# A change to a kernel

A Trainium2 kernel in Tile. Each change is traced through the code before it is run; then its result is given, and at the end why.

## The inputs

From the reference program:

~~~python
D_MODEL = 1024
BATCH = 1
SEQ = 2048
DEPTH = 1
D_MIX = D_MODEL
D_CONV = D_MIX // 2
CONV_GROUPS = 8
CONV_GROUP_DIM = D_CONV // CONV_GROUPS
CONV_K_MIX = 3
DN_HEADS = 4
DN_HEAD_DIM = (D_MIX - D_CONV) // DN_HEADS
DN_QK = DN_HEADS * DN_HEAD_DIM
DN_V = DN_HEADS * DN_HEAD_DIM
CONV_K_QKV = 4
CHUNK = 64
FFN_HIDDEN = ((8 * D_MODEL // 3 + 255) // 256) * 256
N_MOD = 6
EPS = 1e-6
P_IN = 3 * D_CONV + 2 * DN_QK + 2 * DN_V + 2 * DN_HEADS
kernel_name = 'hybrid_conv_deltanet_adaln_layer'
_drawn_inputs = setup_inputs
def setup_inputs(seed: int = 0) -> dict:
    key = jax.random.key(seed)
    ks = jax.random.split(key, 20)
    f32 = jnp.float32
    L, D = DEPTH, D_MODEL
    def normal(k, shape, scale):
        return jax.random.normal(k, shape, f32) * scale
    dt = jnp.exp(jax.random.uniform(ks[12], (L, DN_HEADS), f32) * (math.log(0.1) - math.log(0.001)) + math.log(0.001))
    return {
        'x': normal(ks[0], (BATCH, SEQ, D), 1.0),
        'c': normal(ks[1], (BATCH, D), 1.0),
        'w_ada': normal(ks[2], (L, D, N_MOD * D), 0.5 * D ** -0.5),
        'b_ada': normal(ks[3], (L, N_MOD * D), 0.02),
        'w_ada_final': normal(ks[4], (D, 2 * D), 0.5 * D ** -0.5),
        'b_ada_final': normal(ks[5], (2 * D,), 0.02),
        'g_norm_mix': 1.0 + normal(ks[6], (L, D), 0.1),
        'g_norm_ffn': 1.0 + normal(ks[7], (L, D), 0.1),
        'g_norm_final': 1.0 + normal(ks[8], (D,), 0.1),
        'w_in': normal(ks[9], (L, D, P_IN), D ** -0.5),
        'conv_w_mix': normal(ks[10], (L, CONV_K_MIX, D_CONV), CONV_K_MIX ** -0.5),
        'conv_w_qkv': normal(ks[11], (L, CONV_K_QKV, 2 * DN_QK + DN_V), CONV_K_QKV ** -0.5),
        'a_log': jnp.log(jax.random.uniform(ks[13], (L, DN_HEADS), f32, minval=1.0, maxval=16.0)),
        'dt_bias': dt + jnp.log(-jnp.expm1(-dt)),
        'g_conv_out': 1.0 + normal(ks[14], (L, D_CONV), 0.1),
        'g_dn_out': 1.0 + normal(ks[15], (L, DN_HEAD_DIM), 0.1),
        'w_out': normal(ks[16], (L, D_MIX, D), D_MIX ** -0.5),
        'w_gate_up': normal(ks[17], (L, D, 2 * FFN_HIDDEN), D ** -0.5),
        'w_down': normal(ks[18], (L, FFN_HIDDEN, D), FFN_HIDDEN ** -0.5),
    }
def setup_inputs(seed=0):
    import zlib
    import numpy as np
    out = dict(_drawn_inputs(seed))
    spreads = {}
    factors = {'a_log': 11.51,
     'g_conv_out': 3.069,
     'g_dn_out': 4.508,
     'g_norm_ffn': 2.769,
     'dt_bias': 2.739}
    for name, (base, spread) in spreads.items():
        noise = np.random.default_rng([zlib.crc32(name.encode()), seed]).standard_normal(out[name].shape)
        drawn = base * np.exp(spread * noise) if base else spread * noise
        out[name] = jnp.asarray(drawn.astype(out[name].dtype))
    for name, factor in factors.items():
        out[name] = (out[name] * factor).astype(out[name].dtype)
    return out
~~~

## The kernel

This version passes the check below. Parts that the changes do not touch are left out, as marked.

~~~python
from collections import defaultdict, deque
from contextlib import ExitStack
import numpy as np
import concourse.bass as bass
import concourse.bacc as bacc
import concourse.tile as tile
from concourse import mybir
from concourse.bass_utils import run_bass_kernel_spmd
from concourse._compat import with_exitstack
F32 = mybir.dt.float32
F32R = mybir.dt.float32r
AF = mybir.ActivationFunctionType
ALU = mybir.AluOpType
AX = mybir.AxisListType
PSUM = bass.MemoryType.PSUM
DRAM = bass.MemoryType.DRAM
P = 128
D = 1024
S = 2048
KD = D // P
DC = 512
NH = 4
FF = 2816
EPS = 1e-6
BLK = 512
NB = S // BLK
CH = BLK // P
BASE = 32
NBASE = P // BASE
LEVELS = (32,)
NF = FF // P
NCV, NLV, NCHN = 4, 6, 4
Q = 6
PRE = 3
KPS = 0, 2, 3, 1
POLL = -1
HALF = 1024
def constants():
    i = np.arange(P)
    r, c = i[:, None], i[None, :]
    parts = [r == c, r <= c, r > c, r // 64 == c // 64]
    for b in LEVELS:
        parts.append((r // (2 * b) == c // (2 * b)) & (r % (2 * b) < b) & (c % (2 * b) >= b))
    parts.append(r // BASE == np.arange(NBASE)[None, :])
    return np.ascontiguousarray(np.concatenate(parts, axis=1).astype(np.float32))
class Clock:
    AGAIN = {"EngineType.PE": 0.0, "EngineType.Pool": 0.14}
    COST = {"TensorTensor": (0.09, 1.05), "TensorScalarPtr": (0.14, 1.06), "TensorCopy": (0.08, 0.56),
            "Reciprocal": (0.08, 6.4), "TensorReduce": (0.08, 2.0), "StreamTranspose": (0.1, 1.05)}
    def __init__(self):
        self.pe, self.gaps, self.free_at = 0.0, defaultdict(lambda: [[0.0, 1e9]]), {}
        self.touched, self.used = defaultdict(list), defaultdict(float)
        self.slots, self.orders, self.begun = defaultdict(list), defaultdict(list), defaultdict(float)
        self.func, self.fast, self.pinned, self.kept = None, None, False, set()
# ... lines 55 to 70 left out
    def box(ap):
        dims, at = ap.ap, ap.offset
        if bass.MemoryType.DRAM in str(ap.space):
            return 0, 1, at, at + 1 + sum((n - 1) * abs(st) for st, n in dims)
        pitch, size = dims[0]
        p, f = divmod(at, pitch) if pitch else (0, at)
        return p, p + size if pitch else 128, f, f + 1 + sum((n - 1) * abs(st) for st, n in dims[1:])
    def ready(self, ap, write=False, eng=None):
        a, b, c, d = self.box(ap)
        return max([0.0] + [t + (0.2 if x != eng else self.AGAIN.get(eng, 0.1)) for (e, f, g, h), w, t, x in self.touched[ap.name]
                            if (w or write) and a < f and e < b and c < h and g < d])
    def touch(self, ap, write, end, eng):
        a, b, c, d = self.box(ap)
        rows = self.touched[ap.name]
        if write:
            rows[:] = [r for r in rows if not (a <= r[0][0] and r[0][1] <= b and c <= r[0][2] and r[0][3] <= d)]
        rows.append(((a, b, c, d), write, end, eng))
    def place(self, tensor):
        tag = getattr(tensor, "tag", None)
        if tag is None:
            return 0.0
        if tensor.name not in self.free_at:
            row, t = self.slots[tag], self.begun[tag]
            if len(row) >= tensor.tag_meta.bufs:
                old = row.pop(next((n for n, x in enumerate(row) if x not in self.kept), 0))
                t = max(t, self.used[old])
            row.append(tensor.name)
            self.free_at[tensor.name] = t
        return self.free_at[tensor.name]
    def next_free(self, name, n):
        tag = next((t for t in self.slots if t.startswith(name + "_")), None)
        row = [x for x in self.slots[tag] if x not in self.kept] if tag else []
        return max(self.used[x] for x in row[:n]) if len(row) >= 4 else 0.0
# ... lines 104 to 165 left out
    def skip(self, t):
        self.pe = max(self.pe, t)
    def order(self, eng, begin, i):
        if self.pinned:
            self.orders[eng].append((begin, len(self.orders[eng]), i))
    def pin(self, tc):
        edge = mybir.DependencyInfo(mybir.DependencyClass.NoSync, mybir.DependencyReason.DATA)
        for rows in self.orders.values():
            rows = [r[2] for r in sorted(rows, key=lambda r: r[:2])]
            for a, b in zip(rows, rows[1:]):
                tc.add_manual_dep(b, a.name, edge, reason="order")
@with_exitstack
def layer_kernel(ctx, tc, x, c, w_ada, b_ada, w_ada_final, b_ada_final, g_norm_mix, g_norm_ffn, g_norm_final,
# ... lines 179 to 182 left out
    w_ada, w_in, w_out, w_gate_up, w_down = w_ada[0], w_in[0], w_out[0], w_gate_up[0], w_down[0]
    mm = nc.tensor.matmul
    g0 = ctx.enter_context(tc.tile_pool(name="g0", bufs=1, side="left"))
    gr = ctx.enter_context(tc.tile_pool(name="gr", bufs=1, side="right"))
    wr = ctx.enter_context(tc.tile_pool(name="wr", bufs=4, side="left"))
    sp = ctx.enter_context(tc.tile_pool(name="sp", bufs=4, side="left"))
    wctx, rctx = ctx.enter_context(ExitStack()), ctx.enter_context(ExitStack())
    wc = wctx.enter_context(tc.tile_pool(name="wc", bufs=4, side="left"))
    dr = ctx.enter_context(tc.tile_pool(name="dr", bufs=1, space=DRAM))
    pd = ctx.enter_context(tc.tile_pool(name="pd", bufs=4, space=PSUM))
    pm = ctx.enter_context(tc.tile_pool(name="pm", bufs=4, space=PSUM))
    def dense_ps():
        return pd.tile([P, 512], F32, name="pd")
    def misc_ps():
        return pm.tile([P, 512], F32, name="pm")
    class Split:
        def __init__(self, ectx, lctx, right, small):
            self.right, self.small = right, small
            self.pr = ectx.enter_context(tc.tile_pool(name="pr", bufs=1, side="right"))
            self.pl = lctx.enter_context(tc.tile_pool(name="pl", bufs=1, side="left"))
            self.ps = lctx.enter_context(tc.tile_pool(name="ps", bufs=1, side="left"))
        def tile(self, shape, dtype, name, **kw):
            pool = self.pr if name in self.right else self.ps if name in self.small else self.pl
            return pool.tile(shape, dtype, name=name, **kw)
    def h4(t):
        return t.rearrange("p (a b) -> p a b", a=4)
    def bc(col, n):
        return col.unsqueeze(2).to_broadcast([P, col.shape[1], n])
    def bm(mat, a):
        return mat.unsqueeze(1).to_broadcast([P, a, mat.shape[1]])
# ... lines 213 to 216 left out
    FIRST_CHAINS = "head_chain", "diagonal_chain", "level_chain", "chunk_chain", "out_chain"
    def spawn(gen, delay=1):
        side.append([gen, delay, gen.__name__ not in FIRST_CHAINS])
        side.sort(key=lambda e: e[2])
    room = {}
    def take(tag, n):
        while room[tag] < n:
            yield POLL
        room[tag] -= n
    def take_now(tag, n):
        while room[tag] < n:
            tick(True)
        room[tag] -= n
    def give(tag, n):
        room[tag] += n
    def due(w, low):
        banks, w = (w[0], w[1:]) if isinstance(w[0], int) else (1, w)
        late, w = (w[0], w[1:]) if isinstance(w[0], float) else (0.3, w)
        return max([clock.next_free("pm", banks + low), *(clock.ready(t) for t in w)]) + late
    def tick(must=False):
# ... lines 237 to 255 left out
    def drain():
        while side:
            tick(True)
    def dmm(*args, **kw):
        mm(*args, **kw)
        count[0] += 1
        if count[0] % (Q // 2 if mixing[0] else Q) == 0:
            tick()
    crow = sp.tile([P, BLK], F32, name="ht", bufs=2)[:KD, :P]
    nc.scalar.dma_start(crow, c.rearrange("o (j p) -> (o j) p", p=P))
    ck = g0.tile([P, (4 + len(LEVELS)) * P + NBASE], F32, name="ck")
# ... lines 267 to 270 left out
    ones_r = g0.tile([P, P], F32R, name="ones_r")
    one = g0.tile([P, 1], F32, name="ss", bufs=4)
# ... lines 273 to 275 left out
    mhalf = g0.tile([P, CH], F32, name="mhalf")
    nc.vector.memset(mhalf, -0.5)
    epsc = g0.tile([P, 1], F32, name="epsc")
    nc.vector.memset(epsc, EPS)
    nc.gpsimd.memset(g0.tile([P, 32], F32, name="pad"), 0.0)
    nc.gpsimd.memset(gr.tile([P, 504], F32, name="pad"), 0.0)
    col = {}
    def columns(name, queue, rows):
        r0, n_all = 0, sum(cnt for _, _, cnt in rows)
        prow = sp.tile([P, BLK], F32, name="ht", bufs=2)[:n_all, :P]
        pc = g0.tile([P, n_all], F32, name=name)
        for n, ap, cnt in rows:
            queue.dma_start(prow[r0:r0 + cnt, :], ap)
            col[n] = pc[:, r0:r0 + cnt]
            r0 += cnt
        return prow, pc
    def turn(prow, pc):
        pt = misc_ps()
        n = pc.shape[1]
        nc.tensor.transpose(pt[:, :n], prow, ident[:n, :n])
        nc.scalar.copy(pc, pt[:, :n])
# ... lines 297 to 303 left out
    cs = g0.tile([P, KD], F32, name="cs")
# ... lines 305 to 307 left out
    lo_engines = deque()
    def raw_w(src, shape, name="wraw"):
        raw = wr.tile(shape, F32, name=name)
        nc.sync.dma_start(raw, src)
        return raw
    def split_w(raw, shape):
        hi = wc.tile(shape, F32R, name="whi")
        nc.scalar.copy(hi, raw)
        lo = wc.tile(shape, F32R, name="wlo")
        (lo_engines.popleft() if lo_engines else nc.vector).tensor_sub(lo, raw, hi.bitcast(F32))
        return hi, lo
    def col_strip(w, c0):
        shape = [P, KD, P]
        return split_w(raw_w(w[:, c0:c0 + P].rearrange("(k p) n -> p k n", p=P), shape), shape)
    def out_strip(n, kp):
        src = w_out[kp * 2 * P:(kp + 1) * 2 * P, n * 512:(n + 1) * 512].rearrange("(k p) n -> p k n", p=P)
        return split_w(raw_w(src, [P, 2, 512]), [P, 2, 512])
    rowv = {}
    def requests():
        for b in range(NB):
            for c0 in (2048, 1536, 2560, 3072):
                for h in range(NH):
                    yield col_strip, w_in, c0 + h * P
            for m in range(4):
                for c0 in (512, 1024, 0):
                    yield col_strip, w_in, c0 + m * P
            for n in range(2):
                for kp in KPS:
                    yield out_strip, n, kp
    reqs, ready, bg = requests(), deque(), deque()
    def fill(n):
        while len(ready) < n:
            r = next(reqs, None)
            if r is None:
                break
            ready.append(r[0](*r[1:]))
            if bg:
                try:
                    next(bg[0])
                except StopIteration:
                    bg.popleft()
    def next_w():
        fill(PRE + 1)
        return ready.popleft()
    def proj(ps, w, hh, hl, ks=range(KD)):
        wh, wl = w
        for k in ks:
            dmm(ps, wh[:, k, :], hh[:, k, :], start=(k == 0), stop=False)
            dmm(ps, wh[:, k, :], hl[:, k, :], start=False, stop=False)
            dmm(ps, wl[:, k, :], hh[:, k, :], start=False, stop=(k == KD - 1))
    temps = [wr, "wraw", 4]
    def temp(dtype=F32):
        return temps[0].tile([P, D], dtype, name=temps[1], bufs=temps[2])
    def mod_gen(w, c0, fin):
        acc = temp()
        clock.kept.add(acc.name)
        for k in range(KD):
            raw = temp()
            nc.sync.dma_start(raw, w[k * P:(k + 1) * P, c0:c0 + D])
            if k == 0:
                nc.vector.tensor_scalar_mul(acc, raw, cs[:, 0:1])
            else:
                nc.vector.scalar_tensor_tensor(acc, raw, cs[:, k:k + 1], acc, op0=ALU.mult, op1=ALU.add)
            yield
        yield from fin(acc)
        clock.kept.discard(acc.name)
    def settled(*tiles):
        yield
        yield
        while clock.pinned and due(tiles, 0) + 2 > clock.pe:
            yield
    def col_sums(acc, n):
        ps = dense_ps()
        for j in range(n):
            mm(ps[:, j * 16:(j + 1) * 16], acc[:, j * P:(j + 1) * P], ones[:, :16], start=True, stop=True)
        return ps[:, :n * 16].rearrange("p (j n) -> p j n", n=16)[:, :, 0]
    def to_col(acc, bias, t, gain=None):
        yield from settled(acc)
        nc.vector.tensor_add(t, col_sums(acc, KD), bias)
        if gain is not None:
            nc.vector.scalar_tensor_tensor(t, t, 1.0, gain, op0=ALU.add, op1=ALU.mult)
    def row_tile(t):
        return lambda ns, ps: nc.scalar.copy(t[:, ns], ps)
    def row_dram(t):
        def put(ns, ps):
            row = sp.tile([P, BLK], F32, name="ht", bufs=2)[0:1, :]
            nc.scalar.copy(row, ps[0:1, :])
            nc.sync.dma_start(t[:, ns], row)
        return put
    def to_row(acc, bias_row, put):
        brow = temp()[0:1, :]
        nc.sync.dma_start(brow, bias_row)
        nc.vector.tensor_add(acc[0:1, :], acc[0:1, :], brow)
        if mixing[0]:
            yield from settled(acc)
            for ns in (slice(n * 512, (n + 1) * 512) for n in range(2)):
                ps = misc_ps()
                mm(ps, ones, acc[:, ns], start=True, stop=True)
                put(ns, ps)
            return
# ... lines 408 to 411 left out
        for ns in halves:
            lo.append(sp.tile([P, BLK], F32R, name="ht", bufs=2))
# ... lines 414 to 420 left out
        clock.kept.discard(hi.name)
    def rms_scale(ss, n, n_el):
        nc.gpsimd.tensor_scalar(ss, ss, 1.0 / n_el, EPS, op0=ALU.mult, op1=ALU.add)
        nc.gpsimd.tensor_tensor(ss, ss, mhalf[:, :n], op=ALU.pow)
    def sum_squares(t):
        ss = g0.tile([P, 1], F32, name="ss", bufs=4)
        junk = sp.tile([P, D], mybir.dt.bfloat16, name="ht", bufs=2)
        nc.scalar.activation(junk, t, AF.Square, accum_out=ss)
        rms_scale(ss, 1, D)
        return ss
    def load_norm(src, pool, name):
        tiles = []
        for _ in load_norm_steps(src, pool, name, tiles):
            pass
        return tiles
    def load_norm_steps(src, pool, name, tiles):
        for i in range(CH):
            if i % 2 == 0:
                pair = pool.tile([P, 2, D], F32, name=name, bufs=2)
            xt = pair[:, i % 2, :]
            nc.sync.dma_start(xt, src[i])
            nc.scalar.activation(xt, xt, AF.Identity, scale=sum_squares(xt))
            tiles.append(xt)
            yield
    def transpose_k(tiles, k):
        ps = misc_ps()
        for i in range(CH):
            nc.tensor.transpose(ps[:, i * P:(i + 1) * P], tiles[i][:, k * P:(k + 1) * P], ident)
        return ps
    def scale_split(ps, k, gcol, scol, hh, hl):
        nc.scalar.activation(ps, ps, AF.Identity, scale=gcol[:, k:k + 1], bias=scol[:, k:k + 1])
        nc.scalar.copy(hh[:, k, :], ps)
        nc.vector.tensor_sub(hl[:, k, :], ps, hh[:, k, :].bitcast(F32))
    def transpose_split(tiles, gcol, scol, hh, hl):
        for k in range(KD):
            yield tuple(tiles)
            scale_split(transpose_k(tiles, k), k, gcol, scol, hh, hl)
    x1d = [dr.tile([P, D], F32, name=f"x1_{i}") for i in range(S // P)]
    gate_fd = dr.tile([1, D], F32, name="gate_fd")
    Gm, Sm, Gf, Sf = (g0.tile([P, KD], F32, name=n) for n in ("Gm", "Sm", "Gf", "Sf"))
    xTd = [dr.tile([KD, P, BLK], F32, name=f"xT{b}") for b in range(NB)]
    def second_norm(b):
        for i in range(CH):
# ... lines 464 to 467 left out
            for q in range(2):
# ... lines 469 to 472 left out
                t = sp.tile([P, BLK], F32, name="ht", bufs=2)
# ... lines 474 to 476 left out
    SUMS = ("A11", "A12", "S2", "S1", "S3", "S4", "A22")
    A = {}
    actx2 = ctx.enter_context(ExitStack())
    def split_k(hl, ks, t):
        hi, lo = (a[:, ks, :] for a in hl)
        nc.scalar.copy(hi, t)
        nc.vector.tensor_sub(lo, t, hi.bitcast(F32))
    def load_scaled(t, b, k):
        nc.sync.dma_start(t, xTd[b][k])
        nc.scalar.activation(t, t, AF.Identity, scale=Gf[:, k:k + 1], bias=Sf[:, k:k + 1])
    def first_sums(A):
        pool = actx2.enter_context(tc.tile_pool(name="pA", bufs=1, side="right", reuse_waits="tile"))
        def tiles(n):
            return [pool.tile([P, 4, BLK], F32R, name=n + e) for e in ("h", "l")]
        for n in SUMS[:-1]:
            A[n] = tiles(n)
        for k in range(4):
            t = pool.tile([P, 4, BLK], F32, name="A22" + "hl"[k % 2])
# ... lines 495 to 512 left out
    def last_sum(A):
        for q in range(2):
            t = temp().rearrange("p (k n) -> p k n", k=2)
            for k in range(2):
                load_scaled(t[:, k, :], 1, 4 + 2 * q + k)
            split_k(A["A22"], slice(2 * q, 2 * q + 2), t)
            yield 1
    sumd = {n: dr.tile([2, P, 2, BLK], F32, name=n + "d") for n in SUMS}
    def second_sums():
        def y():
            return temp()[:, :BLK]
        for k in range(4):
            def put(n, t):
                nc.sync.dma_start(sumd[n][k // 2, :, k % 2, :], t)
# ... lines 527 to 547 left out
    def refill(A, n):
        for q in range(2):
            t = temp().rearrange("p (k n) -> p k n", k=2)
            nc.sync.dma_start(t, sumd[n][q])
            split_k(A[n], slice(2 * q, 2 * q + 2), t)
    with ExitStack() as actx:
        ap_ = Split(rctx, actx, {"hTh", "hTl", "kq", "kd", "vt", "zs", "E", "X", "lv", "ch", "Dg", "state"},
                    {"halo0", "halo1", "uhalo0", "uhalo1", "edge", "uedge", "et", "strict_r", "gones_r", "junkd", "nk", "nq", "sk",
                     "bk", "rq", "cb", "ab2", "sp_y", "sp_n", "sp_e", "sp_s", "sp_z", "sp_p", "g", "beta",
                     "g_hi", "g_lo", "eg", "so"})
        hT = [ap_.tile([P, KD, BLK], F32R, name=n) for n in ("hTh", "hTl")]
        strict_r, gones_r = (ap_.tile([P, P], F32R, name=n) for n in ("strict_r", "gones_r"))
        def cv_tile(shape):
            return ap_.tile(shape, F32, name="cv", bufs=NCV)
        def lv_tile(shape, dtype=F32):
            return ap_.tile(shape, dtype, name="lv", bufs=NLV)
        def ch_tile(shape):
            return ap_.tile(shape, F32, name="ch", bufs=NCHN)
        def xblock(b):
            return load_norm([x[(b * CH + i) * P:(b * CH + i + 1) * P, :] for i in range(CH)], ap_, "kq")
        halo = ap_.tile([P, 12, 3], F32, name="halo0")
        uhalo = ap_.tile([P, 4, 2], F32, name="uhalo0")
        nc.gpsimd.memset(halo, 0.0)
        nc.gpsimd.memset(uhalo, 0.0)
        state = ap_.tile([P, NH * P], F32, name="state")
        xt0, pre = [], []
        xsteps = load_norm_steps([x[i * P:(i + 1) * P, :] for i in range(CH)], ap_, "kq", xt0)
        def part_mod(c0, js, slots):
            n = len(js) * P
            acc = ap_.tile([P, D], F32, name="zs" if c0 else "gate_m")[:, :n]
            for k in range(KD):
                raw = next(slots)[:, :n]
                nc.sync.dma_start(raw, w_ada[k * P:(k + 1) * P, c0 + js[0] * P:c0 + js[0] * P + n])
                if k == 0:
                    nc.vector.tensor_scalar_mul(acc, raw, cs[:, 0:1])
                else:
                    nc.vector.scalar_tensor_tensor(acc, raw, cs[:, k:k + 1], acc, op0=ALU.mult, op1=ALU.add)
                if k % 2:
                    next(xsteps, None)
            return acc
        def part_slots(names):
            while True:
                for n in names:
                    if n == "wraw":
                        yield wr.tile([P, D], F32, name=n)
                    elif n == "ym":
                        yield ap_.tile([P, BLK], F32, name=n, bufs=8)
                    else:
                        yield ap_.tile([P, D], F32, name=n)
        def part_norm(js, names):
            g, sh = Gm[:, js[0]:js[-1] + 1], Sm[:, js[0]:js[-1] + 1]
            b_g, gain, b_s = (col[n][:, js[0]:js[-1] + 1] for n in ("b_cm", "g_mix", "b_sm"))
            slots = part_slots(names)
            nc.scalar.copy(g, col_sums(part_mod(D, js, slots), len(js)))
            nc.gpsimd.tensor_add(g, g, b_g)
            nc.gpsimd.tensor_scalar_add(g, g, 1.0)
            nc.gpsimd.tensor_mul(g, g, gain)
            acc = part_mod(0, js, slots)
            if not pre:
                fill(4)
            early = [transpose_k(xt0, k) for k in js[:3]]
            nc.vector.tensor_add(sh, col_sums(acc, len(js)), b_s)
            for i, k in enumerate(js):
                scale_split(early[i] if i < len(early) else transpose_k(xt0, k), k, Gm, Sm, *hT)
        def part_proj(h):
            pre.append((ready.popleft(), dense_ps()))
            clock.kept.add(pre[-1][1].name)
            proj(pre[h][1], pre[h][0], *hT, ks=range(5))
        def proj_ab(ps, ks):
            for k in ks:
                mm(ps[:16, :], wabs[:, k, :], hT[0][:, k, :], start=(k == 0), stop=False)
                mm(ps[:16, :], wabs[:, k, :], hT[1][:, k, :], start=False, stop=(k == KD - 1))
        lo_engines.extend([nc.vector] + [nc.gpsimd] * 3)
        big = ["kd", "vt", "yah", "yal"]
        part_norm(range(5), ["wraw"] * 4 + big)
        wab = g0.tile([P, KD, 8], F32, name="wab")
        nc.sync.dma_start(wab, w_in[:, 3584:3592].rearrange("(k p) n -> p k n", p=P))
        wabs = g0.tile([P, KD, 16], F32R, name="wabs")
        nc.scalar.copy(wabs[:, :, 0:8], wab)
        nc.gpsimd.tensor_sub(wabs[:, :, 8:16], wab, wabs[:, :, 0:8].bitcast(F32))
        ps_ab = misc_ps()
        clock.kept.add(ps_ab.name)
        proj_ab(ps_ab, range(5))
        for h in range(2):
            part_proj(h)
        part_norm(range(5, KD), ["ym"] * 8 + big)
        for h in range(2, NH):
            part_proj(h)
        nc.sync.dma_start(ck[:, P:], cst[:, P:])
        cols_b = columns("pcb", nc.sync, [("cw_mix", conv_w_mix.rearrange("o t (j p) -> (o t j) p", p=P), 12),
                                          ("cw_qkv", conv_w_qkv.rearrange("o t (j p) -> (o t j) p", p=P), 48),
                                          ("g_conv", g_conv_out.rearrange("o (j p) -> (o j) p", p=P), 4),
                                          ("g_dn", g_dn_out, 1)])
        turn(*cols_b)
        def cast_row(name, ap):
            t = g0.tile([P, NH], F32, name=name)
            nc.sync.dma_start(t, ap.to_broadcast([P, NH]))
            return t
        alog, dtb = cast_row("alog", a_log), cast_row("dtb", dt_bias)
        nexpa = g0.tile([P, NH], F32, name="nexpa")
        nc.scalar.copy(strict_r, strict)
        nc.scalar.copy(gones_r, gones)
        gate_m = ap_.tile([P, D], F32, name="gate_m")
        bg.append(mod_gen(w_ada, 2 * D, lambda acc: to_row(acc, b_ada[:, 2 * D:3 * D], row_tile(gate_m))))
        for b in range(NB):
            hh, hl = hT
            room.update(lv=NLV, cv=NCV, ch=NCHN)
            if b:
                spawn(second_norm(b - 1), 4)
            if b == 1:
                bg.append(mod_gen(w_ada, 4 * D, lambda acc: to_col(acc, col["b_cf"], Gf, col["g_ffn"])))
                bg.append(mod_gen(w_ada, 3 * D, lambda acc: to_col(acc, col["b_sf"], Sf)))
            if b == 2:
                bg.append(mod_gen(w_ada, 5 * D, lambda acc: to_row(acc, b_ada[:, 5 * D:6 * D], row_dram(gate_fd))))
            nhalo = ap_.tile([P, 12, 3], F32, name=f"halo{(b + 1) % 2}")
            nuh = ap_.tile([P, 4, 2], F32, name=f"uhalo{(b + 1) % 2}")
            edge = ap_.tile([P, 12, 3], F32, name="edge")
            uedge = ap_.tile([P, 4, 2], F32, name="uedge")
            kT = ap_.tile([P, NH, BLK], F32, name="kq", bufs=2)
            qT = ap_.tile([P, NH, BLK], F32, name="kq", bufs=2)
            kd = ap_.tile([P, NH, CH, P], F32, name="kd")
            vt = ap_.tile([P, CH, NH, P], F32, name="vt")
            mxq = ap_.tile([P, 3, BASE, BASE // 2], F32, name="yal")
            xq, mq = mxq[:, 0], mxq[:, 1:3].rearrange("p a s c -> p (a s c)").rearrange("p (s c) -> p s c", c=BASE)
            zs = ap_.tile([P, NH, BLK], F32, name="zs")
            junkd = ap_.tile([P, P], mybir.dt.bfloat16, name="junkd")
            nk, nq, sk, bk, rq = (ap_.tile([P, NH, CH], F32, name=n) for n in ("nk", "nq", "sk", "bk", "rq"))
            yah = ap_.tile([P, NH, BLK], F32R, name="yah")
            yal = ap_.tile([P, NH, BLK], F32R, name="yal")
            Ed, Ms, Mms, Xs, ybs = [], [], [], [], []
            done = {"k": 0, "q": 0, "v": 0, "kk": 0, "inv": 0, "vt": 0, "rq": 0, "z": 0, "ya": 0, "mx": 0, "dg": 0}
            def t16(name):
                return ap_.tile([P, CH, NH], F32, name=name)
            def brd(v):
                return v.unsqueeze(1).to_broadcast([P, CH, NH])
            def to_tokens(src):
                ps = misc_ps()
                for j in range(CH):
                    nc.tensor.transpose(ps[:, j * P:(j + 1) * P], src[:, j * P:(j + 1) * P], ident)
                return ps
            def sumsq(ps, acc, h):
                for j in range(CH):
                    js = slice(j * P, (j + 1) * P)
                    nc.scalar.activation(junkd, ps[:, js], AF.Square, accum_out=acc[:, h, j:j + 1])
            def wait(key, n):
                while done[key] < n:
                    yield POLL
            def head_chain(ps, b=b):
# ... lines 696 to 703 left out
                ab2 = ap_.tile([P, CH, 16], F32, name="ab2")
# ... lines 705 to 710 left out
                ex = ap_.tile([P, 2, CH, NH], F32, name="sp_e")
# ... lines 712 to 731 left out
                g_hi = ap_.tile([P, CH, NH], F32R, name="g_hi")
# ... lines 733 to 744 left out
                eg = ap_.tile([P, 3, CH, NH], F32, name="eg")
                nc.scalar.activation(eg.rearrange("p a j h -> p (a j h)"), ps[:, :48], AF.Exp)
                done["eg"] = eg
                for h in range(NH):
# ... lines 749 to 759 left out
                    e = ap_.tile([P, CH, P], F32, name="E", bufs=4)
# ... lines 761 to 763 left out
                Dg = ap_.tile([P, NH, CH, BASE], F32, name="Dg")
                for h in range(NH):
# ... lines 766 to 778 left out
                    M = ap_.tile([P, CH, P], F32, name="ym", bufs=8)
# ... lines 780 to 788 left out
                dm = dr.tile([nblk, P, BASE], F32, name=f"dm{b}")
                dx = dr.tile([2, nblk, P, HB], F32, name=f"dx{b}")
# ... lines 791 to 810 left out
                xc = ap_.tile([P, 2, NH * CH, HB], F32, name="Dg")
# ... lines 812 to 817 left out
                for h in range(NH):
                    X = ap_.tile([P, CH, P], F32, name="X", bufs=4)
# ... lines 820 to 826 left out
            def level_chain(hs):
                H = P // 2
                def hh4(t):
                    return t.rearrange("p (j c) -> p j c", j=CH)
# ... lines 831 to 852 left out
                T, Y = {}, {}
# ... lines 854 to 878 left out
            def q_chain():
                for h in range(NH):
                    yield from wait("q", h + 1)
                    yield from wait("kk", h + 1)
                    yield 2, qT[:, h, :]
                    sumsq(to_tokens(qT[:, h, :]), nq, h)
                    pkq = misc_ps()
                    for j in range(CH):
                        js = slice(j * P, (j + 1) * P)
                        mm(pkq[:, js], kT[:, h, js], qT[:, h, js], start=True, stop=True)
                    nc.vector.tensor_mul(Ed[h], h4(pkq), Ed[h])
                    nc.gpsimd.tensor_scalar_add(nq[:, h], nq[:, h], EPS)
                    nc.gpsimd.tensor_tensor(rq[:, h], nq[:, h], mhalf[:, :CH], op=ALU.pow)
                    nc.gpsimd.tensor_scalar_mul(rq[:, h], rq[:, h], float(P) ** -0.5)
                    yield 1
                done["rq"] = 1
            def diagonal_chain(M, dst):
                yield from take("lv", 1)
                md = lv_tile([P, CH, NBASE, BASE])
                nc.gpsimd.tensor_mul(md, M.rearrange("p j (b c) -> p j b c", c=BASE), by_base(BASE))
                yield md,
                nc.vector.tensor_reduce(dst, md.rearrange("p j b c -> p j c b"), op=ALU.add, axis=AX.X)
                give("lv", 1)
                mm_ = ap_.tile([P, CH, P], F32, name="ym", bufs=8)
                nc.gpsimd.tensor_mul(mm_, M, bm(lmask[LEVELS[0]], CH))
                Mms.append(mm_)
                done["dg"] += 1
            def by_base(n):
                return bmask.unsqueeze(1).unsqueeze(3).to_broadcast([P, CH, NBASE, n])
            def v_chain(h, src):
                while "sk" not in done:
                    yield POLL
                yield src, sk
                pv = to_tokens(src)
                give("cv", 1)
                nc.vector.tensor_mul(vt[:, :, h, :], h4(pv), bc(sk[:, h], P))
                done["vt"] += 1
            def chunk_chain():
                yield from wait("vt", NH)
                yield from wait("inv", 2)
                yield from wait("rq", 1)
                eg = done["eg"]
                hsl = [slice(h * P, (h + 1) * P) for h in range(NH)]
                for j in range(CH):
# ... lines 923 to 928 left out
                    if first:
                        R = vt[:, j]
                    else:
# ... lines 932 to 938 left out
                        R = ch_tile([P, NH, P])
# ... lines 940 to 949 left out
                    W = ch_tile([P, NH, P])
# ... lines 951 to 965 left out
            def out_chain(j, o):
                hsl = [slice(h * P, (h + 1) * P) for h in range(NH)]
                so = ap_.tile([P, NH], F32, name="so", bufs=2)
# ... lines 969 to 981 left out
                nc.vector.scalar_tensor_tensor(oT, oT, col["g_dn"], zs[:, :, j * P:(j + 1) * P],
                                               op0=ALU.mult, op1=ALU.mult)
                ybh = ap_.tile([P, NH, P], F32R, name="ym", bufs=8)
                ybl = ap_.tile([P, NH, P], F32R, name="ym", bufs=8)
                nc.scalar.copy(ybh, oT)
                nc.vector.tensor_sub(ybl, oT, ybh.bitcast(F32))
                give("ch", 1)
                clock.kept.discard(o.name)
                ybs.append((ybh, ybl))
            def conv(cv, u, taps, back):
                n = len(taps) - 1
                nc.vector.tensor_scalar_mul(cv, u, taps[n])
                for t in range(n - 1, -1, -1):
                    nc.vector.scalar_tensor_tensor(cv[:, n - t:], u[:, :BLK - n + t], taps[t], cv[:, n - t:],
                                                   op0=ALU.mult, op1=ALU.add)
                nc.vector.tensor_add(cv[:, :n], cv[:, :n], back)
            def halo_terms(sums, raw, taps):
                k, n = raw.shape[1:]
                taps = taps.rearrange("p (t m) -> p t m", m=k)
                part = ap_.tile([P, k, n], F32, name="et")
                for i in range(n):
                    tap = taps[:, i, :].unsqueeze(2).to_broadcast([P, k, n - i])
                    nc.gpsimd.tensor_mul(part[:, :, i:] if i else sums, raw[:, :, i:], tap)
                    if i:
                        nc.gpsimd.tensor_add(sums[:, :, :n - i], sums[:, :, :n - i], part[:, :, i:])
            if b:
                ps_ab = misc_ps()
            proj_ab(ps_ab, range(0 if b else 5, KD))
            clock.kept.discard(ps_ab.name)
            spawn(head_chain(ps_ab), 1)
            spawn(q_chain(), 1)
            for key, c0, dstT in (("k", 2048, kT), ("q", 1536, qT), ("v", 2560, None)):
                clock.pinned = clock.pinned or key == "q"
                for h in range(NH):
                    m = (c0 - 1536) // P + h
                    if pre:
                        w, ps = pre.pop(0)
                        proj(ps, w, hh, hl, range(5, KD))
                        clock.kept.discard(ps.name)
                        fill(h + 1)
                    else:
                        w, ps = next_w(), dense_ps()
                        proj(ps, w, hh, hl)
                    take_now("cv", 1)
                    cv = cv_tile([P, BLK])
                    conv(cv, ps, [col["cw_qkv"][:, t * 12 + m:t * 12 + m + 1] for t in range(4)], halo[:, m, :])
                    nc.scalar.copy(edge[:, m, :], ps[:, BLK - 3:])
                    nc.scalar.activation(cv if dstT is None else dstT[:, h, :], cv, AF.Silu)
                    done[key] += 1
                    if dstT is not None:
                        give("cv", 1)
                    else:
# ... lines 1034 to 1036 left out
            for h in range(NH):
                w = next_w()
                ps = dense_ps()
                proj(ps, w, hh, hl)
                nc.scalar.activation(zs[:, h, :], ps, AF.Silu)
                done["z"] += 1
            def mix_chain(m, cv):
# ... lines 1044 to 1087 left out
            for n in range(2):
# ... lines 1089 to 1115 left out
                for t in range(CH):
                    row = b * CH + t
                    take_now("cv", 1)
                    xr = ap_.tile([P, BLK], F32, name="cb", bufs=2)
# ... lines 1120 to 1127 left out
    final_d = {n: dr.tile([1, D], F32, name=n) for n in ("go_d", "so_d")}
# ... lines 1129 to 1131 left out
    fp = fctx.enter_context(tc.tile_pool(name="fp", bufs=1, side="left", reuse_waits="tile"))
    temps[:] = fp, "y", 3
    NPAIR = NF // 2
    ORDER = ("A11", "S1", "A12", "S2", "S4", "S3", "A22")
    FIRST = ("A11", "A21", "A12", "A22")
    actd = {(hf, i): dr.tile([CH, P, len(ORDER), P], F32, name=f"act{hf}_{i}") for hf in range(2) for i in range(NPAIR)}
    def load_strips(m):
        return [raw_w(w_gate_up[:, c0:c0 + P].rearrange("(k p) n -> p k n", p=P), [P, KD, P])
                for c0 in (m * P, FF + m * P)]
    def bg_step():
        if bg:
            try:
                next(bg[0])
            except StopIteration:
                bg.popleft()
    def prep_weights(raw, W):
# ... lines 1148 to 1153 left out
        t3 = fp.tile(half, F32, name="T3", bufs=2)
# ... lines 1155 to 1162 left out
        hi = fp.tile(half, F32R, name="t3h", bufs=2)
        lo = fp.tile(half, F32R, name="t3l", bufs=2)
# ... lines 1165 to 1170 left out
    def product(ps, w, a, start):
        (wh, wl, k0), (ah, al) = w, a
        for k in range(4):
            first = dict(start=start and k == 0, skip_group_check=not start)
            dmm(ps, wh[:, k0 + k, :], ah[:, k, :], stop=False, **first)
            first["start"] = False
            dmm(ps, wh[:, k0 + k, :], al[:, k, :], stop=False, **first)
            dmm(ps, wl[:, k0 + k, :], ah[:, k, :], stop=k == 3, **first)
    def sg_tile():
        return fp.tile([P, BLK], F32, name="sg", bufs=6)
    def store(hf, i, j, t):
        nc.sync.dma_start(actd[hf, i][:, :, j, :].rearrange("c p t -> p c t"), h4(t))
    def pair_sums(hf, i, acts):
# ... lines 1184 to 1190 left out
        for o, f, a, c_ in (("S1", "add", "A21", "A22"), ("S3", "subtract", "A11", "A21"),
                            ("S2", "subtract", "S1", "A11"), ("S4", "subtract", "A12", "S2")):
            t[o] = fp.tile([P, BLK], F32, name="S", bufs=4)
# ... lines 1194 to 1196 left out
    def second_half():
        yield from second_norm(NB - 1)
        yield from second_sums()
    jobs, sums = deque(), deque()
    def work():
        for q in (jobs, sums):
            while q:
                try:
                    next(q[0])
                    break
                except StopIteration:
                    q.popleft()
    def work_off():
        while jobs or sums:
            work()
    strips = [(hf, m) for hf in range(2) for m in range(NF)]
    raws, Ws, acts = {}, {}, {}
    def load_next():
        s = next(strip_it, None)
        if s is not None:
            raws[s] = load_strips(s[1])
    def prep_next():
        s = next(prep_it, None)
        if s is not None:
            Ws[s] = {}
            jobs.append(prep_weights(raws.pop(s), Ws[s]))
    def run(hf, ms, refills):
        W = [Ws.pop((hf, m)) for m in ms]
# ... lines 1225 to 1264 left out
        for i, w in enumerate(W):
            product(c_[i], w["B22"], A["S4"], False)
            nc.vector.tensor_add(s2[i], s2[i], c_[i])
            t = fp.tile([P, BLK], F32, name="act", bufs=4)
# ... lines 1269 to 1273 left out
        def tail(i):
            t = fp.tile([P, BLK], F32, name="act", bufs=4)
            nc.scalar.activation(t, a[i], AF.Silu)
            nc.vector.tensor_mul(t, t, s5[i])
            acts["A2" + "12"[ms[i] % 2]] = t
            work()
# ... lines 1280 to 1287 left out
    h0, h1 = slice(0, 512), slice(512, D)
    def cut(hl, s):
        return [t[:, s] for t in hl]
    def prep_first():
        first_w["gate"] = wr.tile([P, D], F32, name="wraw")
        nc.sync.dma_start(first_w["gate"], gate_fd.to_broadcast([P, D]))
        raw = [raw_w(w_down[m * P:(m + 1) * P, :], [P, D]) for m in range(2)]
        def steps():
            yield
            yield
            for r in raw:
                nc.gpsimd.tensor_mul(r, r, first_w["gate"])
            yield
            for k, r in zip("12", raw):
                x = split_w(r, [P, D])
                DW[0]["B" + k + "1"], DW[0]["B" + k + "2"] = cut(x, h0), cut(x, h1)
                yield
# ... lines 1305 to 1334 left out
    dp = ctx.enter_context(tc.tile_pool(name="dp", bufs=1, side="right", reuse_waits="tile"))
# ... lines 1336 to 1341 left out
    def load_item(n):
# ... lines 1343 to 1346 left out
        for i in groups[g]:
            w = 4 if i == 0 else 7
            raw = dp.tile([P, 7, P], F32, name="ra", bufs=3)[:, :w, :]
            nc.sync.dma_start(raw, actd[s // CH, i][s % CH][:, :w, :])
            raws[n].append(raw)
        if g == 0:
            for u in range(2):
                t = dp.tile([P, D], F32, name=f"acc{s}_{u}")
                nc.sync.dma_start(t, x1d[s // CH * 8 + u * CH + s % CH])
                accs[s, u] = t
    def lo_engine(g, q, e):
        return nc.vector if (e == "x" if g == last else q == 0 and g) else nc.gpsimd
    def split_item(n):
# ... lines 1360 to 1363 left out
        for q, (i, raw) in enumerate(zip(groups[g], raws.pop(n))):
            X = {}
            for e, c0, c1 in (("x", 0, 5 if i else 4),) + ((("y", 5, 7),) if i else ()):
                hl = [dp.tile([P, 5 if e == "x" else 2, P], F32R, name=e + p, bufs=4 if e == "x" else 6) for p in "hl"]
# ... lines 1368 to 1387 left out
    dwa = ctx.enter_context(tc.tile_pool(name="dwa", bufs=1, side="left", reuse_waits="tile"))
    def d_tile(k, n, e):
        if k == 2:
            return wc.tile([P, n], F32R, name="whi" if e == "h" else "wlo")
        if n > 512:
            return dwa.tile([P, n], F32R, name="d" + e, bufs=6)
        return sp.tile([P, n], F32R, name="ht", bufs=2) if k else dwa.tile([P, n], F32R, name="v" + e)
    def d_pair(k, n):
        return [d_tile(k, n, e) for e in "hl"]
    def hi_part(hl, raw):
        nc.scalar.copy(hl[0], raw)
    def lo_part(hl, raw):
        nc.vector.tensor_sub(hl[1], raw, hl[0].bitcast(F32))
    def load_pair(i):
        raws["w", i] = [raw_w(w_down[m * P:(m + 1) * P, :], [P, D]) for m in (2 * i, 2 * i + 1)]
    def gate_pair(i):
        for r in raws["w", i]:
            for hs in (h0, h1):
                nc.gpsimd.tensor_mul(r[:, hs], r[:, hs], gate_f[:, hs])
                yield
    def down_weights(i, between):
        k, W = (i - 1) % 3, DW[i]
        raw = raws.pop(("w", i))
        (b11, b12), (b21, b22) = ((r[:, h0], r[:, h1]) for r in raw)
        t = dp.tile([P, D], F32, name="T")
# ... lines 1413 to 1441 left out
    def prep_group(g):
# ... lines 1443 to 1450 left out
        if g == last:
            yield
            for n in ("go_d", "so_d", "g"):
                fin[n] = wr.tile([P, D], F32, name="wraw")
# ... lines 1455 to 1461 left out
    def dproduct(ps, parts, start):
        for q, (a, w) in enumerate(parts):
            (ah, al), (wh, wl) = a, w
            first = dict(start=start and q == 0, skip_group_check=not start)
            dmm(ps, ah, wh, stop=False, **first)
            first["start"] = False
            dmm(ps, ah, wl, stop=False, **first)
            dmm(ps, al, wh, stop=q == len(parts) - 1, **first)
    def add(s, u, ns, ps):
        nc.vector.tensor_add(accs[s, u][:, ns], accs[s, u][:, ns], ps)
    def row(s, u):
        r = s // CH * 8 + u * CH + s % CH
        return slice(r * P, (r + 1) * P)
    def finish(s, u):
        t = accs[s, u]
        ss = sum_squares(t)
        yield 3
        for hs in (h0, h1):
            p = misc_ps()
            nc.scalar.activation(p, t[:, hs], AF.Identity, scale=ss)
            nc.vector.tensor_mul(t[:, hs], p, fin["go_d"][:, hs])
            nc.gpsimd.tensor_add(t[:, hs], t[:, hs], fin["so_d"][:, hs])
            yield 1
        yield 1
        nc.sync.dma_start(out[row(s, u), :], t)
    def finish_last(s, u):
        a, go, so = accs[s, u], fin["go_d"], fin["so_d"]
        m = dp.tile([P, D], F32, name="T")[:, h0]
        s2 = [g0.tile([P, 1], F32, name="ss", bufs=4) for _ in range(2)]
        junk = sp.tile([P, D], mybir.dt.bfloat16, name="ht", bufs=2)
# ... lines 1492 to 1499 left out
        c0, c1 = slice(0, 256), slice(256, 512)
# ... lines 1501 to 1508 left out
    for n, (g, s) in enumerate(items):
# ... lines 1510 to 1512 left out
        G, X = groups[g], acts_d.pop(n)
        ahead = split_item(n + 1)
        def parts(a, w):
            return [(x[a], DW[i][w]) for x, i in zip(X, G)]
# ... lines 1517 to 1556 left out
        def p7(a=a, s=s, q=parts("S3", "T3")):
            dproduct(a, q, False)
            add(s, 1, h1, a)
        def p4(a=a, s=s, q=parts("A22", "T4"), g=g):
            dproduct(a, q, False)
            add(s, 1, h0, a)
            if g == last and s < 2 * CH - 1:
                spawn(finish(s, 1), 1)
# ... lines 1565 to 1569 left out
    for _ in end:
        pass
    drain()
_INS = ["x", "c", "w_ada", "b_ada", "w_ada_final", "b_ada_final", "g_norm_mix", "g_norm_ffn", "g_norm_final",
        "w_in", "conv_w_mix", "conv_w_qkv", "a_log", "dt_bias", "g_conv_out", "g_dn_out", "w_out", "w_gate_up",
        "w_down"]
def kernel(**inputs):
# ... lines 1577 to 1580 left out
    for n, a in given.items():
        arrays[f"in_{n}_dram"] = a
        args.append(nc.dram_tensor(f"in_{n}_dram", a.shape, mybir.dt.from_np(a.dtype), kind="ExternalInput").ap())
    args.append(nc.dram_tensor("out_0_dram", (1, S, D), F32, kind="ExternalOutput").ap())
# ... lines 1585 to 1589 left out
~~~

## The check

Each version is built for the chip and then run in the instruction-level simulator with its race detector on. The run must end, and the outputs must be finite and agree with the reference within bounds. A version can fail by a data race, a semaphore race, a deadlock, NaN or inf, wrong values, a read of memory that it has not written, or a refusal by the build. The simulator fills memory that was never written with NaN and refuses most reads of bytes that still belong to an earlier tile. Tile gives a tile its slot at its first write; tiles of one tag take their slots in the order in which the code first writes them, while other ready work may be reordered; a deadlock over slots is found when the kernel is built. The race detector takes semaphore waits and drains, with what follows from them, as order. Queue order serves between TensorE's matmuls and transposes, except in the row-tile case below; on another engine it does not order a compute instruction's write after an earlier compute instruction's read, whatever the distance. It also counts as data races, when nothing orders them, two engines on one PSUM bank and 32-partition quadrant, reads included; two matmuls from different row tiles of one tiling mode into one bank and quadrant; and two Pool instructions in which different Q7 cores both read or both write the same 16 partitions, the cores being counted from each operand's start partition. A wait on an engine's compute instruction covers its earlier compute instructions. Most reads of SBUF or PSUM bytes last written under another tensor's name are refused, padding included.

## Change 1, to the kernel above

~~~diff
--- before.py
+++ after.py
@@ -377,7 +377,7 @@
         while clock.pinned and due(tiles, 0) + 2 > clock.pe:
             yield
     def col_sums(acc, n):
-        ps = dense_ps()
+        ps = misc_ps()
         for j in range(n):
             mm(ps[:, j * 16:(j + 1) * 16], acc[:, j * P:(j + 1) * P], ones[:, :16], start=True, stop=True)
         return ps[:, :n * 16].rearrange("p (j n) -> p j n", n=16)[:, :, 0]
@@ -570,69 +570,95 @@
         nc.gpsimd.memset(halo, 0.0)
         nc.gpsimd.memset(uhalo, 0.0)
         state = ap_.tile([P, NH * P], F32, name="state")
-        xt0, pre = [], []
-        xsteps = load_norm_steps([x[i * P:(i + 1) * P, :] for i in range(CH)], ap_, "kq", xt0)
-        def part_mod(c0, js, slots):
-            n = len(js) * P
-            acc = ap_.tile([P, D], F32, name="zs" if c0 else "gate_m")[:, :n]
+        PARTS = range(3), range(3, 6), range(6, KD)
+        pre = []
+        pairs = [ap_.tile([P, 2, D], F32, name="kq", bufs=2) for _ in range(2)]
+        xt0 = [pairs[i // 2][:, i % 2, :] for i in range(CH)]
+        def x_load(i):
+            nc.sync.dma_start(xt0[i], x[i * P:(i + 1) * P, :])
+        def x_norm():
+            ss = []
+            for i in range(CH + 1):
+                if i < CH:
+                    ss.append(sum_squares(xt0[i]))
+                if i:
+                    nc.scalar.activation(xt0[i - 1], xt0[i - 1], AF.Identity, scale=ss[i - 1])
+        def part_slots():
+            while True:
+                for _ in range(8):
+                    yield ap_.tile([P, BLK], F32, name="ym", bufs=8)
+                for n in ("kd", "vt", "yah", "yal"):
+                    t = ap_.tile([P, 4, BLK], F32, name=n)
+                    for i in range(4):
+                        yield t[:, i]
+        def part_raw(c0, js):
             for k in range(KD):
-                raw = next(slots)[:, :n]
-                nc.sync.dma_start(raw, w_ada[k * P:(k + 1) * P, c0 + js[0] * P:c0 + js[0] * P + n])
+                raw = next(slots)[:, :len(js) * P]
+                nc.sync.dma_start(raw, w_ada[k * P:(k + 1) * P, c0 + js[0] * P:c0 + (js[-1] + 1) * P])
+                yield k, raw
+        def part_sums(c0, js):
+            n = len(js)
+            if c0 and js[0] == 0:
+                ps = misc_ps()
+                for k, raw in part_raw(c0, js):
+                    for j in range(n):
+                        mm(ps[:, j:j + 1], raw[:, j * P:(j + 1) * P], cs[:, k:k + 1], start=k + j == 0,
+                           stop=k == KD - 1, skip_group_check=True)
+                return ps[:, :n]
+            acc = ap_.tile([P, D], F32, name="zs" if c0 else "gate_m")[:, :n * P]
+            for k, raw in part_raw(c0, js):
                 if k == 0:
                     nc.vector.tensor_scalar_mul(acc, raw, cs[:, 0:1])
                 else:
                     nc.vector.scalar_tensor_tensor(acc, raw, cs[:, k:k + 1], acc, op0=ALU.mult, op1=ALU.add)
-                if k % 2:
-                    next(xsteps, None)
-            return acc
-        def part_slots(names):
-            while True:
-                for n in names:
-                    if n == "wraw":
-                        yield wr.tile([P, D], F32, name=n)
-                    elif n == "ym":
-                        yield ap_.tile([P, BLK], F32, name=n, bufs=8)
-                    else:
-                        yield ap_.tile([P, D], F32, name=n)
-        def part_norm(js, names):
+            return col_sums(acc, n)
+        def part_norm(js):
             g, sh = Gm[:, js[0]:js[-1] + 1], Sm[:, js[0]:js[-1] + 1]
             b_g, gain, b_s = (col[n][:, js[0]:js[-1] + 1] for n in ("b_cm", "g_mix", "b_sm"))
-            slots = part_slots(names)
-            nc.scalar.copy(g, col_sums(part_mod(D, js, slots), len(js)))
-            nc.gpsimd.tensor_add(g, g, b_g)
-            nc.gpsimd.tensor_scalar_add(g, g, 1.0)
-            nc.gpsimd.tensor_mul(g, g, gain)
-            acc = part_mod(0, js, slots)
-            if not pre:
-                fill(4)
-            early = [transpose_k(xt0, k) for k in js[:3]]
-            nc.vector.tensor_add(sh, col_sums(acc, len(js)), b_s)
-            for i, k in enumerate(js):
-                scale_split(early[i] if i < len(early) else transpose_k(xt0, k), k, Gm, Sm, *hT)
-        def part_proj(h):
+            if js[0] == 0:
+                x_load(0)
+                x_load(1)
+            nc.vector.tensor_add(g, part_sums(D, js), b_g)
+            nc.vector.scalar_tensor_tensor(g, g, 1.0, gain, op0=ALU.add, op1=ALU.mult)
+            if js[0] == 0:
+                x_load(2)
+                x_load(3)
+                x_norm()
+            sums = part_sums(0, js)
+            if len(pre) < NH:
+                fill(2)
+            early = [transpose_k(xt0, k) for k in js]
+            nc.vector.tensor_add(sh, sums, b_s)
+            for ps, k in zip(early, js):
+                scale_split(ps, k, Gm, Sm, *hT)
+        def part_start():
             pre.append((ready.popleft(), dense_ps()))
             clock.kept.add(pre[-1][1].name)
-            proj(pre[h][1], pre[h][0], *hT, ks=range(5))
         def proj_ab(ps, ks):
             for k in ks:
                 mm(ps[:16, :], wabs[:, k, :], hT[0][:, k, :], start=(k == 0), stop=False)
                 mm(ps[:16, :], wabs[:, k, :], hT[1][:, k, :], start=False, stop=(k == KD - 1))
-        lo_engines.extend([nc.vector] + [nc.gpsimd] * 3)
-        big = ["kd", "vt", "yah", "yal"]
-        part_norm(range(5), ["wraw"] * 4 + big)
+        slots = part_slots()
+        lo_engines.extend([nc.vector] * 4)
+        part_norm(PARTS[0])
+        for h in range(2):
+            part_start()
+            proj(pre[h][1], pre[h][0], *hT, ks=PARTS[0])
+        part_norm(PARTS[1])
         wab = g0.tile([P, KD, 8], F32, name="wab")
         nc.sync.dma_start(wab, w_in[:, 3584:3592].rearrange("(k p) n -> p k n", p=P))
         wabs = g0.tile([P, KD, 16], F32R, name="wabs")
         nc.scalar.copy(wabs[:, :, 0:8], wab)
         nc.gpsimd.tensor_sub(wabs[:, :, 8:16], wab, wabs[:, :, 0:8].bitcast(F32))
+        for h in range(2):
+            proj(pre[h][1], pre[h][0], *hT, ks=PARTS[1])
+        for h in range(2, NH):
+            part_start()
+            proj(pre[h][1], pre[h][0], *hT, ks=range(6))
         ps_ab = misc_ps()
         clock.kept.add(ps_ab.name)
-        proj_ab(ps_ab, range(5))
-        for h in range(2):
-            part_proj(h)
-        part_norm(range(5, KD), ["ym"] * 8 + big)
-        for h in range(2, NH):
-            part_proj(h)
+        proj_ab(ps_ab, range(6))
+        part_norm(PARTS[2])
         nc.sync.dma_start(ck[:, P:], cst[:, P:])
         cols_b = columns("pcb", nc.sync, [("cw_mix", conv_w_mix.rearrange("o t (j p) -> (o t j) p", p=P), 12),
                                           ("cw_qkv", conv_w_qkv.rearrange("o t (j p) -> (o t j) p", p=P), 48),
@@ -1006,7 +1032,7 @@
                         nc.gpsimd.tensor_add(sums[:, :, :n - i], sums[:, :, :n - i], part[:, :, i:])
             if b:
                 ps_ab = misc_ps()
-            proj_ab(ps_ab, range(0 if b else 5, KD))
+            proj_ab(ps_ab, range(0 if b else 6, KD))
             clock.kept.discard(ps_ab.name)
             spawn(head_chain(ps_ab), 1)
             spawn(q_chain(), 1)
@@ -1016,7 +1042,7 @@
                     m = (c0 - 1536) // P + h
                     if pre:
                         w, ps = pre.pop(0)
-                        proj(ps, w, hh, hl, range(5, KD))
+                        proj(ps, w, hh, hl, PARTS[2])
                         clock.kept.discard(ps.name)
                         fill(h + 1)
                     else:
~~~

### Trace

Step 1, the diff in order.
- `col_sums` takes its bank from tag `pm` (4 slots) instead of `pd` (4 slots). Its visible callers are `to_col` and the new `part_sums`.
- The prologue now has three parts, `range(3), range(3, 6), range(6, KD)`. The x pairs are allocated at once on tag `kq` (bufs 2), and `x_load`/`x_norm` replace the generator.
- `part_slots` yields eight `ym` tiles, then four slices of each of `kd`, `vt`, `yah`, `yal`. Tag `wraw` is no longer used there.
- `part_sums` forms the first scale sum on TensorE in one `pm` bank. The other sums keep the VectorE accumulator in `zs` or `gate_m`.
- `part_norm`: Gm is built on VectorE, and `fill(2)` is called while fewer than four projections are open.
- `part_start` and the calls: four `pd` banks stay open, with k in pieces 0-2, 3-5, 6-7. `ps_ab` runs k 0-5, then 6-7. `lo_engines` becomes four VectorE entries.
- In the block loop, `range(6, KD)` and `PARTS[2]` finish the groups.

Step 2, the new TensorE sum. `mm(ps[:, j:j + 1], raw[:, j * P:(j + 1) * P], cs[:, k:k + 1], start=k + j == 0, ...)`. With lhsT [128,128] and rhs [128,1], column j of the output at partition m is the sum over p of w_ada[k*128+p, D+j*128+m] times cs[p,k]. Over k 0..7 that is the whole row sum, which the old path got as an accumulation followed by a ones matmul. Both operands are F32 in SBUF, so they are legal.

Three column groups share one bank; do they destroy each other? Only k=0, j=0 has start set. By the Trainium skill's PSUM page, that clears the written bits of the whole 2 KiB bank over the quadrants written, here all four. At k=0, columns 1 and 2 then find clear bits and overwrite; for k=1..7 every column adds. That is the stated idiom of one `first_mm` per bank with disjoint columns.

Could j=1 run before j=0 at k=0? Both need the same `raw` and the same bank, j=0 comes first in the code and makes the tile's first write, and nothing makes j=1 ready sooner. MATMULs then complete in program order. The reader `tensor_add(g, part_sums(D, js), b_g)` covers ps[:, :3], columns which all have writers. This holds.

Step 3, do the `pm` slots suffice? Part 0: the D bank is consumed by the add before the next allocation is needed. Then `sums` takes one slot and `early` three: four live. The add frees `sums`, and each `scale_split` frees one. Part 1: again one D bank, then 1+3=4, with `ps_ab` not yet written, since its `misc_ps()` comes after. Part 2: `ps_ab` is live (1), D `col_sums` (2) is freed; then `sums` plus two transposes, 1+1+2=4. Next `turn(*cols_b)` takes one after those release. No fifth bank is held at any point, and each release depends only on work written earlier. If `early` had three entries in part 2 it would be five, but `range(6, 8)` has two.

Step 4, `to_col` now drawing from `pm` in block 1. It takes one bank, and the add is traced directly after the matmuls with no yield between, so nothing that holds the bank depends on later code. `to_row` under `mixing` takes `pm` banks one at a time from the same `bg` steps. The chains that hold banks across yields are partly left out; no printed line shows four held there.

Step 5, the `pd` slots. `part_start` opens two after part 0 and two after part 1: four. Nothing printed in part 2 takes a fifth, because `col_sums` has left `pd`. In the block loop, h=0..3 finish the four before `dense_ps()` is called again.

Accumulation: for h=0,1, `start=(k == 0)` falls in piece 0-2, pieces 3-5 have neither flag, and k=7 stops in `PARTS[2]`. For h=2,3, `range(6)` starts and `PARTS[2]` ends. Every k occurs once. Separate banks keep the start flags apart. `ps_ab` takes 0..5 then 6..7, with its start once.

Step 6, is hT ready for each k? After part 0, k 0-2 are written by `scale_split`; `proj` reads 0-2. After part 1, 0-5 are written; reads are 3-5, 0-5, and `proj_ab` 0-5. Part 2 writes 6,7 before the loop reads them. No k is read early.

Step 7, weights. Part 0: `fill(2)` makes two strips and two `part_start` calls pop them. Part 1: len(pre)=2, so two more. Part 2: len(pre)=4, no fill. Four whi/wlo slots of four are held. The first `fill(h + 1)` in the loop comes after the h=0 projection, whose last read frees a slot. Four `lo_engines` entries meet four splits.

Step 8, the raw slots. There are six sums of eight raws: 48. One cycle is 8+16=24, so two cycles. Sum 1 uses `ym`, sum 2 `kd` and `vt`, sum 3 `yah` and `yal`, then the same again. A second `kd` tile waits only for sum 2's readers, all earlier in the code. Widths are at most 3*128=384 of 512, and part 2 writes and reads 256. The new [P,4,BLK] tiles are 8 KiB per partition; the later `kd`, `vt`, `yah` and `yal` have the same 2048 words, so the tags do not grow. Only columns just loaded are read, so no NaN filler enters.

Step 9, the x rows. `x_load(0..3)` fill all four pair halves before `x_norm` reads them. `x_norm` at i=0 makes ss0; at i=1 makes ss1 and scales row 0; at i=4 scales row 3 only. At most two `ss` tiles are live at once among these, of four slots. Junk tiles take the two `ht` slots as before. Transposes follow the scaling in the code, and Tile orders PE after ScalarE. `kq` gets new tiles in block 0, after the last transpose in part 2.

Step 10, the vector work on Gm. `tensor_add(g, psum, b_g)` has one PSUM input, within VectorE's limit. `scalar_tensor_tensor(g, g, 1.0, gain, add, mult)` gives (g+1)*gain, equal to the removed Pool sequence. `zs` and `gate_m` accumulators are each fully written at k=0 over n*128 columns and read over the same.

Step 11, names. `slots` is bound before the first `part_norm`; `PARTS` and `pre` are in the enclosing scope. Slicing `Gm` by `js[0]:js[-1] + 1` gives 3, 3 and 2 columns.

Step 12, weighing. No failure was found. The riskiest access is the shared bank of the single-column sums, closed by `start=k + j == 0`, with its whole-bank clear; next is the exact four of four `pm` banks in part 2, closed by `range(6, KD)`. Left-out parts of the scheduling clock and chains leave some risk of a slot deadlock. The forecast is a pass.

Verdict before the run: it passes the check (chance of passing: 82 in 100).

### Result

The version passed the check.

## Why change 1 passed

A near version deadlocked:

~~~text
DeadlockException: Deadlock detected!
Tile whi_632 (needed by I-633, InstTensorCopy from kernel.py::315) is waiting for a slot of tag 'whi' (without tag= or offset=, a tile's tag is its name) of pool 'wc' (bufs=4); all of that tag's slots are held by whi_255, whi_261, whi_366, whi_372.
Tile pd_494 (needed by I-495, InstMatmult from kernel.py::382) is waiting for a slot of tag 'pd' (without tag= or offset=, a tile's tag is its name) of pool 'pd' (bufs=4); all of that tag's slots are held by pd_290, pd_300, pd_424, pd_443.
[cut]
~~~

From that version to this one:

~~~diff
--- before.py
+++ after.py
@@ -378,5 +378,5 @@
             yield
     def col_sums(acc, n):
-        ps = dense_ps()
+        ps = misc_ps()
         for j in range(n):
             mm(ps[:, j * 16:(j + 1) * 16], acc[:, j * P:(j + 1) * P], ones[:, :16], start=True, stop=True)
@@ -600,5 +600,5 @@
             n = len(js)
             if c0 and js[0] == 0:
-                ps = dense_ps()
+                ps = misc_ps()
                 for k, raw in part_raw(c0, js):
                     for j in range(n):
~~~

It could most easily have broken in `part_norm(PARTS[2])`, the third part. By then `part_start` has opened four `pd` banks, all of the tag's slots. They stay open because k 6 and 7 are projected only in the block loop, by `proj(ps, w, hh, hl, PARTS[2])`, and those need hT columns that the third part's sums produce.

With `ps = dense_ps()` in `col_sums`, a sum in the third part needs a fifth `pd` bank. None is released until after that sum: a cycle. The message fits: `pd_494`, needed by matmul I-495, waits while `pd_290`, `pd_300`, `pd_424` and `pd_443` are held, likely the four open projections. The four held `whi` tiles are likely their weights, so `whi_632` waits behind the same stall.

`ps = misc_ps()` in `col_sums` removes the request. `pm` holds enough: in the third part `ps_ab`, `sums` and two transposes make four of four, and the scale sum's bank is released earlier. The deciding rule, that a tile waits for a slot and the build reports the cycle, comes from the message; the counts come from the code.

The kernel before the change used `dense_ps()` in `col_sums` too, but had only two projections open when its second part was summed.

On a chip. No chip run of this version is shown, and a pass in the simulator leaves that open.

The trace in hindsight. The forecast was right. Step 5 decided it: four `pd` banks stay open and "`col_sums` has left `pd`". Step 3's count of `pm`, four at most, supplies the other half. The recount of 48 raws, 24 per cycle, and four weight slots agrees with the code. Step 4 rested in part on left-out chains; the result settles the doubt about a slot deadlock there and in step 12.

To carry over. When accumulation groups are left open across a prologue, count the slots they hold against every later tile of that tag that must be written before they can close, helper functions included. Then recount the tag to which such a helper is moved.
